# A change to a kernel

A Trainium2 kernel in Tile. Each change is traced through the code before it is run; then its result is given, and at the end why.

## The inputs

From the reference program:

~~~python
D_MODEL = 1024
BATCH = 1
SEQ = 2048
DEPTH = 2
N_EVEN = (DEPTH + 1) // 2
N_ODD = DEPTH // 2
NSA_HEADS = 8
NSA_KV_HEADS = 2
NSA_GROUP = NSA_HEADS // NSA_KV_HEADS
NSA_HEAD_DIM = 64
NSA_WIDTH = NSA_HEADS * NSA_HEAD_DIM
NSA_KV_WIDTH = NSA_KV_HEADS * NSA_HEAD_DIM
CMP_BLOCK = 32
CMP_STRIDE = 16
SLC_BLOCK = 64
SLC_TOPK = 8
WINDOW = 512
Q_BLOCK = 128
FORCE_BONUS = 1e4
NEG_INF = -1e30
SGU_GROUPS = 8
SGU_GROUP_DIM = 64
SGU_WIDTH = SGU_GROUPS * SGU_GROUP_DIM
SGU_CHUNK = 128
CONV_WIDTH = D_MODEL
CONV_KERNEL = 31
RMS_EPS = 1e-6
LN_EPS = 1e-5
EVEN_SPLIT_SIZES = (NSA_WIDTH, NSA_KV_WIDTH, NSA_KV_WIDTH, NSA_KV_WIDTH, NSA_KV_WIDTH,
                    NSA_KV_WIDTH, NSA_KV_WIDTH, 3 * NSA_HEADS, NSA_WIDTH,
                    SGU_WIDTH, SGU_WIDTH, SGU_WIDTH)
EVEN_IN_WIDTH = sum(EVEN_SPLIT_SIZES)
EVEN_MIX_WIDTH = NSA_WIDTH + SGU_WIDTH
kernel_name = "nsa_sgu_conformer_hybrid"
_first_inputs = setup_inputs
_narrow_inputs = setup_inputs
~~~

The reference program's inputs, by name, type and shape:

~~~text
x: float32 [1, 2048, 1024]
norm_pre: float32 [2, 1024]
norm_post: float32 [2, 1024]
even_w_in: float32 [1, 1024, 3352]
even_cmp_k_pe: float32 [1, 32, 64]
even_cmp_k_w1: float32 [1, 2048, 64]
even_cmp_k_w2: float32 [1, 64, 64]
even_cmp_v_pe: float32 [1, 32, 64]
even_cmp_v_w1: float32 [1, 2048, 64]
even_cmp_v_w2: float32 [1, 64, 64]
even_sgu_ln_g: float32 [1, 512]
even_sgu_ln_b: float32 [1, 512]
even_sgu_w: float32 [1, 8, 128, 128]
even_sgu_b: float32 [1, 8, 128]
even_w_out: float32 [1, 1024, 1024]
odd_w_in: float32 [1, 1024, 3072]
odd_dw_w: float32 [1, 31, 1024]
odd_dw_b: float32 [1, 1024]
odd_ln_g: float32 [1, 1024]
odd_ln_b: float32 [1, 1024]
odd_w_out: float32 [1, 1024, 1024]
~~~

## The kernel

This version passes the check below. Parts that the changes do not touch are left out, as marked.

~~~python
from contextlib import ExitStack
import concourse.bass as bass
import concourse.tile as tile
from concourse import mybir
from concourse.masks import make_identity
from concourse._compat import with_exitstack
F32 = mybir.dt.float32
F32R = mybir.dt.float32r
I32 = mybir.dt.int32
BF16 = mybir.dt.bfloat16
AF = mybir.ActivationFunctionType
ALU = mybir.AluOpType
AX = mybir.AxisListType
PSUM = bass.MemoryType.PSUM
DRAM = bass.MemoryType.DRAM
P = 128
S = 2048
D = 1024
KT = D // P
NT = S // P
HALF = 1024
NEG = -1e30
LOWEST = -3e38
PICKED = 1e30
TAPS = 31
RMS_EPS = 1e-6
# ... lines 27 to 32 stand in the diff
    def __getitem__(self, i):
        p, k, *rest = i
        return self.parts[k // 4][(p, k % 4, *rest)]
def merge(a, na, b, nb):
    ia = ib = 0
    while a is not None or b is not None:
        if b is None or (a is not None and ia * nb <= ib * na):
            if next(a, merge) is merge:
                a = None
            ia += 1
        else:
            if next(b, merge) is merge:
                b = None
            ib += 1
class Trunk:
    def __init__(self, ctx, tc, args):
        self.tc, self.nc, self.a, self.ctx = tc, tc.nc, args, ctx
        self.n = 0
        self.turns = 0
# ... lines 52 to 60 stand in the diff
    def split(self, hi, lo, src, hi_eng, lo_eng):
        if hi_eng is self.nc.scalar:
            self.nc.scalar.copy(hi, src)
        else:
            hi_eng.tensor_copy(hi, src)
        lo_eng.tensor_tensor(lo, src, hi.bitcast(F32), ALU.subtract)
    def rstd(self, pool, out, mean_sq, eps):
        v = self.nc.vector
        shape = list(out.shape)
        x = self.tile(pool, shape, F32, "rs_x", 2)
        i = self.tile(pool, shape, I32, "rs_i", 2)
        t = self.tile(pool, shape, F32, "rs_t", 2)
        v.tensor_scalar(x, mean_sq, eps, None, ALU.add)
        v.tensor_scalar(i, x.bitcast(I32), 1, None, ALU.logical_shift_right)
        v.tensor_scalar(out.bitcast(I32), i, -1, 0x5F3759DF, ALU.mult, ALU.add)
        v.tensor_scalar(x, x, -0.5, None, ALU.mult)
        for _ in range(3):
            v.tensor_tensor(t, out, out, ALU.mult)
            v.tensor_tensor(t, t, x, ALU.mult)
            v.scalar_tensor_tensor(out, t, 1.5, out, ALU.add, ALU.mult)
    def load_w(self, pool, pieces):
        nc = self.nc
        n = sum(p.shape[1] for p in pieces)
        raw = self.tile(pool, [P, KT, n], F32, "wraw", 1)
        o = 0
        for p in pieces:
            w = p.shape[1]
            nc.sync.dma_start(raw[:, :, o:o + w], p.rearrange("(k p) n -> p k n", p=P))
            o += w
        hi = self.tile(pool, [P, KT, n], F32R, "whi")
        lo = self.tile(pool, [P, KT, n], F32R, "wlo")
        self.split(hi, lo, raw, nc.scalar, nc.gpsimd)
        return hi, lo
    def dense_T(self, w, c0, hs):
# ... lines 95 to 97 left out
        for hhi, hlo in hs:
            o = self.tile(self.ps, [P, 512], F32, "A")
            for k in range(KT):
                wk = slice(c0, c0 + P)
                nc.tensor.matmul(o, whi[:, k, wk], hhi[:, k], start=(k == 0), stop=False)
                nc.tensor.matmul(o, whi[:, k, wk], hlo[:, k], start=False, stop=False)
                nc.tensor.matmul(o, wlo[:, k, wk], hhi[:, k], start=False, stop=(k == KT - 1))
            outs.append(o)
        return outs
    def dense_N(self, out, h, t0, w, c0, n):
# ... lines 108 to 110 left out
        for k in range(KT):
# ... lines 112 to 115 left out
            nc.tensor.matmul(out, hlo[:, k, t0:t0 + P], whi[:, k, c0:c0 + n],
                             start=False, stop=(k == KT - 1))
    def load_rows(self, pool, rows, tags=None, tag="xin", bufs=4):
        xs = []
        for j, r in enumerate(rows):
            if tags is None:
                x = self.tile(pool, [P, D], F32, tag, bufs)
            else:
                if j % 2 == 0:
                    pair = self.tile(pool, [P, 2, D], F32, tags[j // 2])
                x = pair[:, j % 2]
            self.nc.sync.dma_start(x, r)
            xs.append(x)
        return xs
    def normed_T(self, pool, xs, g, bufs, tags=("hhi", "hlo")):
        nc = self.nc
        n = 2 * KT // len(tags)
        parts = [self.tile(pool, [P, n, 512], F32R, t, bufs) for t in tags]
        hhi, hlo = parts if len(tags) == 2 else (Halves(parts[0:2]), Halves(parts[2:4]))
        ss = self.tile(pool, [P, 4], F32, "nss", 2)
        rs = self.tile(pool, [P, 4], F32, "nrs", 2)
        for j, x in enumerate(xs):
            junk = self.tile(pool, [P, D], BF16, "junk")
            nc.scalar.activation(junk, x, AF.Square, scale=1.0 / 32, accum_out=ss[:, j:j + 1])
        self.rstd(pool, rs, ss, RMS_EPS)
        for j, x in enumerate(xs):
            nc.vector.tensor_scalar(x, x, rs[:, j:j + 1], None, ALU.mult)
        for k in range(KT):
            pt = self.tile(self.ps, [P, 512], F32, "T", 2)
            for j in range(4):
                nc.tensor.transpose(pt[:, P * j:P * j + P], xs[j][:, P * k:P * k + P], self.ident)
            nc.scalar.activation(hhi[:, k], pt, AF.Copy, scale=g[:, k:k + 1])
            nc.vector.scalar_tensor_tensor(hlo[:, k], pt, g[:, k:k + 1], hhi[:, k].bitcast(F32),
                                           ALU.mult, ALU.subtract)
        return hhi, hlo
    def setup(self):
        nc, a = self.nc, self.a
        c = self.c = self.pool(self.ctx, "const")
        dr = self.dr = self.pool(self.ctx, "spill", 1, DRAM)
        self.q_d = dr.tile([2, 512, S], F32, name="q_d", tag="q_d")
        self.ksw_d = dr.tile([2, 256, S], F32, name="ksw_d", tag="ksw_d")
        self.vsw_d = dr.tile([S, 4, P], F32, name="vsw_d", tag="vsw_d")
        self.kvc_d = dr.tile([256, S], F32, name="kvc_d", tag="kvc_d")
        self.za_d = dr.tile([512, S], F32, name="za_d", tag="za_d")
        self.ab_d = dr.tile([D, S], F32, name="ab_d", tag="ab_d")
        self.x1_d = dr.tile([S, D], F32, name="x1_d", tag="x1_d")
# ... lines 162 to 169 left out
        self.gpre = c.tile([P, 2, KT], F32, name="gpre", tag="gpre")
    def load_gpre(self):
        for l in range(2):
            self.nc.sync.dma_start(self.gpre[:, l], self.a["norm_pre"][l].rearrange("(k p) -> p k", p=P))
    def setup_sgu(self, pool):
# ... lines 175 to 181 left out
        for q in range(2):
# ... lines 183 to 186 left out
            self.split(v(self.sw_hi), v(self.sw_lo), pt, nc.scalar, nc.vector)
# ... lines 188 to 193 left out
    def project(self, half):
        nc, a = self.nc, self.a
        W = a["even_w_in"][0]
# ... lines 197 to 201 left out
        wv = [self.load_w(self.wp, [col(C_V, 256)])]
# ... lines 203 to 205 left out
        hs = [self.normed_T(hp, x, self.gpre[:, 0], 2) for x in (x0, x1)]
        if half == 0:
            self.setup_sgu(hp)
        def plain_T(w, c0, dst):
            for c, o in enumerate(self.dense_T(w, c0, hs)):
# ... lines 211 to 213 left out
        def split_T(w, c0, dst, f, scale):
            for c, o in enumerate(self.dense_T(w, c0, hs)):
                hi = self.tile(hp, [P, 512], F32R, "sthi", 2)
                lo = self.tile(hp, [P, 512], F32R, "stlo", 2)
                s = slice(t0 + 512 * c, t0 + 512 * c + 512)
                nc.scalar.mul(hi, o, scale)
                nc.vector.scalar_tensor_tensor(lo, o, scale, hi.bitcast(F32), ALU.mult, ALU.subtract)
                nc.sync.dma_start(dst[0, f:f + P, s], hi.bitcast(F32))
                nc.sync.dma_start(dst[1, f:f + P, s], lo.bitcast(F32))
        gvs = [self.tile(hp, [P, 4, 512], F32, "gv", 2) for _ in range(2)]
        wv.append(self.load_w(self.wp, [col(C_V + 256, 256)]))
        for i, w in enumerate(wv):
            for t in range(8):
                o = self.tile(self.ps, [P, 512], F32, "A")
                self.dense_N(o[:, :256], hs[t // 4], P * (t % 4), w, 0, 256)
                nc.scalar.activation(gvs[t // 4][:, t % 4, 256 * i:256 * i + 256], o[:, :256],
                                     AF.Gelu_apprx_tanh)
        w = self.load_w(self.wp, [col(C_KC, 256)])
# ... lines 232 to 234 left out
        for c in range(2):
# ... lines 236 to 244 left out
            for t in range(4):
# ... lines 246 to 249 left out
                self.split(vhi[:, t], vlo[:, t], v, nc.scalar, nc.vector)
            halves.append((vhi, vlo))
            if c == 0:
                w = self.load_w(self.wp, [col(C_KS, P), col(C_KW, P)])
                for ty in range(2):
                    split_T(w, P * ty, self.ksw_d, P * ty, 1.0)
            for g in range(8):
                o = self.tile(self.ps, [P, 512], F32, "A")
                for n, (wt, vt) in enumerate(((self.sw_hi, vhi), (self.sw_hi, vlo), (self.sw_lo, vhi))):
# ... lines 259 to 263 left out
        w = self.load_w(self.wp, [col(C_VS, P), col(C_VW, P + 24)])
        for t in range(8):
            o = self.tile(self.ps, [P, 512], F32, "A")
            self.dense_N(o[:, :280], hs[t // 4], P * (t % 4), w, 0, 280)
            kt = half * 8 + t
            st = self.tile(hp, [P, 4, P], F32R, "vstage", 2)
            self.split(st[:, :, 0:64], st[:, :, 64:128], o[:, :256].rearrange("p (y d) -> p y d", d=64),
# ... lines 271 to 276 left out
        for i in range(2):
            w = self.load_w(self.wp, [col(C_Q + 256 * i, 256)])
# ... lines 279 to 281 left out
        for i in range(4):
            if i % 2 == 0:
                wu = self.load_w(self.wp, [col(C_U + P * i, 256)])
                wz = self.load_w(self.wp, [col(C_ZB + P * i, 256)])
            gu = []
            for c, o in enumerate(self.dense_T(wu, P * (i % 2), hs)):
                st = self.tile(hp, [P, 512], F32, "stage", 4)
                nc.scalar.activation(st, o, AF.Gelu_apprx_tanh)
                gu.append(st)
            for c, o in enumerate(self.dense_T(wz, P * (i % 2), hs)):
# ... lines 292 to 302 left out
                nc.sync.dma_start(self.ab_d[512 + P * i:512 + P * i + P, s:s + 512], st)
        for i in range(2):
            w = self.load_w(self.wp, [col(C_ZA + 256 * i, 256)])
            for j in range(2):
                f = 256 * i + P * j
                for c, o in enumerate(self.dense_T(w, P * j, hs)):
# ... lines 309 to 314 left out
    def compress(self, pool):
# ... lines 316 to 321 left out
        for ty, nm in enumerate(("k", "v")):
            w2 = self.tile(pool, [P, P], F32, "w2")
            nc.gpsimd.memset(w2, 0.0)
            pe = self.tile(pool, [P, 32], F32, "pe")
            for g in range(2):
                r = slice(64 * g, 64 * g + 64)
                nc.sync.dma_start(w2[r, r], a[f"even_cmp_{nm}_w2"][0])
                nc.sync.dma_start(pe[r, :], a[f"even_cmp_{nm}_pe"][0].rearrange("l d -> d l"))
            o = self.tile(self.ps, [P, 512], F32, "A")
            src = self.tile(pool, [P, S], F32, "vhi")
            nc.sync.dma_start(src, self.kvc_d[P * ty:P * ty + P, :])
            w1d = a[f"even_cmp_{nm}_w1"][0].rearrange("(l d) e -> d l e", d=64)
            for l in range(32):
                w1 = w1s[:, l // 8 % 2]
                if l % 8 == 0:
                    for g in range(2):
                        r = slice(64 * g, 64 * g + 64)
                        nc.sync.dma_start(w1[r, :, r], w1d[:, l:l + 8])
                blk = self.tile(pool, [P, P], F32, "blk", 3)
                nc.vector.tensor_scalar(blk[:, :nb], src[:, l:l + 16 * nb - 15:16], pe[:, l:l + 1], None, ALU.add)
                nc.tensor.matmul(o[:, :nb], w1[:, l % 8], blk[:, :nb], start=(l == 0), stop=(l == 31))
            hs = self.tile(pool, [P, P], F32, "hs")
# ... lines 344 to 346 left out
            nc.vector.tensor_tensor(hs[:, :nb], o[:, :nb], th[:, :nb], ALU.mult)
            o2 = self.tile(self.ps, [P, 512], F32, "A")
            if ty == 0:
                nc.tensor.matmul(o2[:, :nb], w2, hs[:, :nb], start=True, stop=True)
                for g in range(2):
                    r, q = slice(64 * g, 64 * g + 64), slice(64 - 64 * g, 128 - 64 * g)
# ... lines 353 to 355 left out
            else:
                nc.tensor.matmul(o2[:nb, :P], hs[:, :nb], w2, start=True, stop=True)
# ... lines 358 to 361 left out
    def attention_consts(self, c):
        nc = self.nc
        self.winm = c.tile([P, 640], F32, name="winm", tag="winm")
        nc.gpsimd.memset(self.winm, 0.0)
        nc.gpsimd.affine_select(out=self.winm[:, :P], in_=self.winm[:, :P], pattern=[[1, P]],
                                compare_op=ALU.is_gt, fill=NEG, base=0, channel_multiplier=-1)
        nc.gpsimd.affine_select(out=self.winm[:, 512:], in_=self.winm[:, 512:], pattern=[[-1, P]],
# ... lines 369 to 378 left out
        self.bonus = c.tile([P, NT, 32], F32, name="bonus", tag="bonus")
        nc.gpsimd.memset(self.bonus, 0.0)
        for u in range(2):
            r = slice(64 * u, 64 * u + 64)
            nc.gpsimd.affine_select(out=self.bonus[r], in_=self.bonus[r], pattern=[[2, NT], [-1, 32]],
                                    compare_op=ALU.is_ge, fill=NEG, base=u, channel_multiplier=0)
            flat = self.bonus[r].rearrange("p t j -> p (t j)")
            nc.gpsimd.memset(flat[:, 0::32], 1e4)
            nc.gpsimd.memset(flat[:, u::34], 1e4)
            nc.gpsimd.memset(flat[:, (u - 1) % 34::34], 1e4)
    def load_q(self, qt):
        nc, ap = self.nc, self.ap_
        hi = self.tile(ap, [P, 8, P], F32R, "qhi", 3)
        lo = self.tile(ap, [P, 4, P], F32R, "qlo", 3)
        src = self.q_d[:, :, P * qt:P * qt + P].rearrange("y (h d) t -> y d h t", d=64)
        for g in range(2):
            r = slice(64 * g, 64 * g + 64)
            nc.sync.dma_start(hi[r].bitcast(F32), src[0])
            nc.sync.dma_start(lo[r].bitcast(F32), src[1, :, 4 * g:4 * g + 4])
        return hi, lo
    def load_kv(self, c):
        nc = self.nc
        s = slice(512 * c, 512 * c + 512)
# ... lines 402 to 410 stand in the diff
        hi, lo = q
        rows = slice(64 * g, 64 * g + 64)
        nc.tensor.matmul(out, hi[:, 4 * g + r, :], K[:, g, ks], start=True, stop=False)
        nc.tensor.matmul(out, lo[rows, r, :], K[rows, g, ks], start=False, stop=True)
    def ttr(self, out, in0, mask, acc):
        self.nc.vector.tensor_tensor_reduce(out=out, in0=in0, in1=mask, scale=1.0, scalar=LOWEST,
                                            op0=ALU.add, op1=ALU.max, accum_out=acc)
    def stage_c(self, qt, g, q):
        nc, ap = self.nc, self.ap_
        Pc = self.tile(ap, [P, 4, P], F32, "Pc", 4)
        mx = self.tile(ap, [P, 4], F32, "cmx", 2)
        sm = self.tile(ap, [P, 4], F32, "csm", 2)
        o = self.tile(self.ps, [P, 4, P], F32, "A", 3)
        mask = self.cmpm[:, 120 - 8 * qt:248 - 8 * qt]
        for r in range(4):
            self.scores(o[:, r], q, g, r, self.Kc, slice(0, P))
        for r in range(4):
            self.ttr(Pc[:, r], o[:, r], mask, mx[:, r:r + 1])
        nc.vector.tensor_scalar(mx, mx, -1.0, None, ALU.mult)
        for r in range(4):
            nc.scalar.activation(Pc[:, r], Pc[:, r], AF.Exp, bias=mx[:, r:r + 1],
                                 accum_out=sm[:, r:r + 1])
        nc.vector.reciprocal(sm, sm)
        if qt == 0:
            nc.vector.tensor_scalar(sm, sm, self.rowok, None, ALU.mult)
        bm = None
        if qt >= 4:
# ... lines 438 to 454 left out
            nc.gpsimd.tensor_tensor(imp, imp, half[:, 1:33], ALU.add)
            nc.gpsimd.tensor_tensor(imp, imp, self.bonus[:, qt], ALU.add)
            nc.vector.max(top, imp)
            nc.vector.match_replace(out=imp, in_to_replace=top, in_values=imp, imm_value=PICKED)
            nc.vector.tensor_scalar(bm, imp, 1e29, NEG, ALU.is_lt, ALU.mult)
        for r in range(4):
            gt = self.gates[:, qt, 4 * g + r:4 * g + r + 1]
            nc.gpsimd.tensor_scalar(Pc[:, r], Pc[:, r], sm[:, r:r + 1], gt, ALU.mult, ALU.mult)
        return Pc, bm
    def stage_s(self, qt, g, pair, q, bm, out):
        nc, ap = self.nc, self.ap_
        mx = self.tile(ap, [P, 2, 2, 5], F32, "smx", 3)
        sm = self.tile(ap, [P, 2, 2], F32, "ssm", 3)
        nm = self.tile(ap, [P, 2, 2], F32, "nm", 3)
        nc.gpsimd.memset(mx, LOWEST)
        w0 = max(0, qt - 4) * P
        d0 = qt * P
        end = d0 + P
        Ps = [self.tile(ap, [P, S], F32, "Ps", 4) for _ in range(2)]
        Pw = [self.tile(ap, [P, 640], F32, "Pw", 4) for _ in range(2)]
        out.append((Ps, Pw))
# ... lines 476 to 494 stand in the diff
                        v = lambda t: t.rearrange("p (j k) -> p j k", k=64)
                        m = bm[:, s // 64:e2 // 64]
                        self.ttr(v(Ps[r][:, s:e2]), v(o[:, :e2 - s]),
                                 m[:, :, None].to_broadcast([P, (e2 - s) // 64, 64]),
                                 mx[:, r, 0, i:i + 1])
                    else:
                        self.ttr(Ps[r][:, s:e2], o[:, :e2 - s], self.winm[:, P:P + e2 - s],
                                 mx[:, r, 0, i:i + 1])
                    i += 1
                if e > d0:
                    self.ttr(Ps[r][:, d0:e], o[:, d0 - s:e - s], self.winm[:, 512:640],
                             mx[:, r, 0, i:i + 1])
                yield
            nc.vector.tensor_reduce(nm[:, r], mx[:, r], AX.X, ALU.max, negate=True)
            for b, (buf, n) in enumerate(((Ps[r], end), (Pw[r], end - w0))):
                nc.scalar.activation(buf[:, :n], buf[:, :n], AF.Exp, bias=nm[:, r, b:b + 1],
                                     accum_out=sm[:, r, b:b + 1])
            nc.vector.reciprocal(sm[:, r], sm[:, r])
            for b, (buf, n) in enumerate(((Ps[r], end), (Pw[r], end - w0))):
                gi = 8 * (b + 1) + 4 * g + h
                nc.gpsimd.tensor_scalar(buf[:, :n], buf[:, :n], sm[:, r, b:b + 1],
                                        self.gates[:, qt, gi:gi + 1], ALU.mult, ALU.mult)
            yield
    def stage_v(self, qt, g, pair, Pc, Ps, Pw):
        nc, ap = self.nc, self.ap_
# ... lines 520 to 528 stand in the diff
            n = 256 * len(two)
            pt = self.tile(self.ps, [P, 512], F32, "T", 4)
            for j, (ps, _) in enumerate(two):
                for r in range(2):
                    c = 256 * j + P * r
                    nc.tensor.transpose(pt[:, c:c + P], ps[r], self.ident)
            hi = self.tile(ap, [P, 512], F32R, "pth", 5)
            lo = self.tile(ap, [P, 512], F32R, "ptl", 5)
            self.turns += 1
            if self.turns % 5:
                self.split(hi[:, :n], lo[:, :n], pt[:, :n], nc.scalar, nc.vector)
            else:
                raw = self.tile(ap, [P, 512], F32, "ptr", 2)
                nc.scalar.copy(raw[:, :n], pt[:, :n])
                nc.scalar.copy(hi[:, :n], pt[:, :n])
                nc.gpsimd.tensor_tensor(lo[:, :n], raw[:, :n], hi[:, :n].bitcast(F32), ALU.subtract)
            return hi, lo
        LAG = 6
        ready = {}
        for i in range(0, len(items) + LAG, 2):
            if i < len(items):
                ready[i] = turn(i)
            i -= LAG
            if i >= 0:
                hi, lo = ready.pop(i)
                for j, (_, v) in enumerate(items[i:i + 2]):
                    c = slice(256 * j, 256 * j + 256)
                    nc.tensor.matmul(O, v, hi[:, c], start=(i + j == 0), stop=False)
                    nc.tensor.matmul(O, v, lo[:, c], start=False, stop=(i + j == len(items) - 1))
# ... lines 558 to 571 stand in the diff
                return
            qt, g, p = units[i]
            if p == 0:
                if g == 0:
                    while loaded[0] <= qt // 4:
                        self.load_kv(loaded[0])
                        loaded[0] += 1
                    q[qt] = self.load_q(qt)
                c[qt, g] = self.stage_c(qt, g, q[qt])
        front(0)
        front(2)
        prev = None
# ... lines 584 to 589 stand in the diff
            if prev is None:
                for _ in s:
                    pass
            else:
                pq = prev[0]
                n_v = (1 + pq + 1 + min(pq, 4) + 1 + 1) // 2 + 3
                merge(s, n_s, self.stage_v(*prev), n_v)
            prev = (qt, g, p, c[qt, g][0], *out[0])
        for _ in self.stage_v(*prev):
            pass
    def wout_pieces(self, W, raws, places, which=range(4), w=None):
        nc = self.nc
# ... lines 602 to 613 stand in the diff
        ys = []
        for n in range(2):
            y = self.tile(self.ps, [P, 512], F32, "A")
            for k in range(KT):
                wh, wl = (part[:, k % 4] for part in w[n, k // 4])
                nc.tensor.matmul(y, hhi[:, k], wh, start=(k == 0), stop=False)
                nc.tensor.matmul(y, hhi[:, k], wl, start=False, stop=False)
                nc.tensor.matmul(y, hlo[:, k], wh, start=False, stop=(k == KT - 1))
            ys.append(y)
            yield
        x = self.tile(pool, [P, D], F32, "x", 5)
        nc.sync.dma_start(x, resid)
        ss = self.tile(pool, [P, 2], F32, "oss", 2)
        rs = self.tile(pool, [P, 1], F32, "ors", 2)
        junk = self.tile(pool, [P, D], BF16, "junk")
        t = self.tile(pool, [P, D], F32, "yn")
        for n, y in enumerate(ys):
            nc.scalar.activation(junk[:, 512 * n:512 * n + 512], y, AF.Square, scale=scale / 32,
                                 accum_out=ss[:, n:n + 1])
        nc.vector.tensor_tensor(ss[:, 0:1], ss[:, 0:1], ss[:, 1:2], ALU.add)
        self.rstd(pool, rs, ss[:, 0:1], RMS_EPS)
        for n, y in enumerate(ys):
            c = slice(512 * n, 512 * n + 512)
            nc.vector.scalar_tensor_tensor(t[:, c], y, rs, gpost[:, c], ALU.mult, ALU.mult)
        nc.gpsimd.tensor_tensor(x, x, t, ALU.add)
        nc.sync.dma_start(write, x)
        yield x
    def load_gpost(self, l, scale):
        g = self.tile(self.lp, [P, D], F32, "gpost")
        self.nc.sync.dma_start(g, self.a["norm_post"][l:l + 1, :].to_broadcast([P, D]))
        if scale != 1.0:
            self.nc.vector.tensor_scalar(g, g, scale, None, ALU.mult)
        return g
    def chunk_tags(self, c):
# ... lines 648 to 676 stand in the diff
        m0 = half * P
        by_phase = lambda t, c: t[:, :, 64 * c:64 * c + 64].rearrange("q p m -> q m p")
        flat = lambda t: t.rearrange("q (m p) -> q m p", p=8)
        self.piece = getattr(self, "piece", 0)
        def load(pieces):
            i, self.piece = self.piece, self.piece + 1
            raw = self.tile(pool, [P, KT, 256], F32, "wraw")
            o = 0
            for p in pieces:
                w = p.shape[1]
                nc.sync.dma_start(raw[:, :, o:o + w], p.rearrange("(k p) n -> p k n", p=P))
                o += w
            where, tag = ((pool, "A"), (inner, "B"))[i % 2]
            hi = self.tile(where, [P, KT, 256], F32R, "whi" + tag)
            lo = self.tile(where, [P, KT, 256], F32R, "wlo" + tag)
            self.split(hi, lo, raw, nc.scalar, nc.gpsimd)
            return hi, lo
        def gated(k):
            w = load([W[:, i * D + P * k:i * D + P * k + P] for i in range(2)])
            yt = self.tile(pool, [P, 8, P], F32, "b4", 5)
            th = self.tile(pool, [P, 2, 512], F32, "b4", 5)
            for c, o in enumerate(self.dense_T(w, P, hs)):
                nc.scalar.activation(th[:, c], o, AF.Tanh, scale=0.5)
            for c, o in enumerate(self.dense_T(w, 0, hs)):
                nc.vector.scalar_tensor_tensor(by_phase(yt, c), flat(th[:, c]), 1.0, flat(o),
                                               ALU.add, ALU.mult)
            nc.sync.dma_start(self.y_d[P * k:P * k + P, :, m0:m0 + P], yt)
        def zgate(k):
            w = load([W[:, 2 * D + P * k:2 * D + P * k + 256]])
            st = [self.tile(pool, [P, 8, P], F32, "b4", 5) for _ in range(2)]
            for c in range(2):
                th = self.tile(pool, [P, 2, 512], F32, "b4", 5)
                for j in range(2):
                    o, = self.dense_T(w, P * j, hs[c:c + 1])
# ... lines 711 to 713 left out
                    yield
            for j in range(2):
                nc.sync.dma_start(self.z_d[P * (k + j):P * (k + j) + P, :, m0:m0 + P], st[j])
        for k in range(KT):
            gated(k)
            if conv and k:
                conv(k - 1)
        for k in range(0, KT, 2):
            yield from zgate(k)
    def load_hs(self):
        return [self.normed_T(self.lp, self.load_rows(self.lp, [self.x1_d[r:r + P, :] for r in range(s, s + 512, P)],
                                                      tag="x", bufs=5),
                              self.gpre[:, 1], 1, self.chunk_tags(c))
                for c, s in enumerate((HALF, HALF + 512))]
    def conv_setup(self, c):
# ... lines 729 to 736 left out
        dwr = self.tile(c, [P, KT, nq], F32, "dwr")
        for k in range(KT):
# ... lines 739 to 742 left out
    def conv_bias(self, pool, tmp):
        nc = self.nc
        b = self.tile(tmp, [P, KT], F32, "cb_in")
        nc.sync.dma_start(b, self.a["odd_dw_b"][0].rearrange("(k p) -> p k", p=P))
        out = self.tile(pool, [P, 8, KT], F32, "cb")
        o = self.tile(self.ps, [P, 512], F32, "A")
        for g in range(8):
            sel = self.tile(tmp, [P, 8, 16], F32, "cb_sel", 2)
            nc.vector.tensor_copy(sel, self.ident[:, None, 16 * g:16 * g + 16].to_broadcast([P, 8, 16]))
            nc.tensor.matmul(o[:, 8 * g:8 * g + 8], sel.rearrange("q p c -> q (p c)"), b, start=True, stop=True)
        nc.scalar.copy(out.rearrange("q g k -> q (g k)"), o[:, :64])
        self.cb = out
    def conv(self, pool, k):
# ... lines 756 to 763 left out
        self.split(wh, wl, wt, nc.vector, nc.vector)
# ... lines 765 to 768 left out
        raw = self.tile(pool, [P, 8, 260], F32, "yraw", 2)
        nc.gpsimd.memset(raw[:, :, 0:4], 0.0)
        for p in range(8):
            nc.sync.dma_start(raw[16 * p:16 * p + 16, :, 4:], by_row(self.y_d, p))
        hi = self.tile(pool, [P, 8, 260], F32R, "yhi")
        lo = self.tile(pool, [P, 8, 260], F32R, "ylo")
        for g2 in range(0, 8, 2):
            s2 = slice(g2, g2 + 2)
            self.split(hi[:, s2], lo[:, s2], raw[:, s2], nc.scalar, nc.vector)
            o = self.tile(self.ps, [P, 2, 256], F32, "A")
            for i in range(2):
# ... lines 780 to 785 left out
                for j in range(5):
                    s = slice(4 - j, 260 - j)
                    for w, y in ((ch, hi), (ch, lo), (cl, hi)):
                        nc.tensor.matmul(o[:, i], w[:, j], y[:, g, s], start=(n == 0), stop=(n == 14))
                        n += 1
                nc.scalar.activation(raw[:, g, 4:], o[:, i], AF.Identity, bias=self.cb[:, g, k:k + 1])
        for p in range(8):
            nc.sync.dma_start(by_row(self.yc_d, p), raw[16 * p:16 * p + 16, :, 4:])
    def layer1_consts(self):
        nc, a, pool = self.nc, self.a, self.lp
        cv = self.tile(pool, [P, 2, KT], F32, "cv")
        for i, nm in enumerate(("odd_ln_g", "odd_ln_b")):
            nc.sync.dma_start(cv[:, i], a[nm][0].rearrange("(k p) -> p k", p=P))
        self.hcv = self.tile(pool, [P, 2, KT], F32, "hcv")
# ... lines 800 to 805 left out
    def gated_norm(self, c, slots, hand):
        nc, pool = self.nc, self.lp
# ... lines 808 to 810 left out
        if c < 2:
            Y = [self.tile(pool, [P, 4, 256], F32, "x", 5) for _ in range(2)]
        else:
            y = self.tile(slots[0], [P, 8, 256], F32, slots[1])
            Y = [y[:, 0:4], y[:, 4:8]]
        h, p = c // 4, 2 * (c % 4)
        def load(dst, src, q):
            for i in range(4):
                r = P * (4 * q + i)
                nc.sync.dma_start(dst[:, i].rearrange("c (p m) -> c p m", p=2),
                                  src[r:r + P, p:p + 2, P * h:P * h + P])
# ... lines 822 to 828 left out
        for q in range(2):
            load(Y[q], self.yc_d, q)
        yield
# ... lines 832 to 835 left out
        yield
        sq = []
        for y in Y:
            v.tensor_tensor(y, y, wide(m), ALU.subtract)
            sq.append(b4())
            nc.scalar.activation(sq[-1], y, AF.Square)
        nc.gpsimd.tensor_tensor(sq[0], sq[0], sq[1], ALU.add)
        yield
        fold(sq[0])
        var = mean(sq[0])
        yield
        rs = self.tile(self.w2, [P, 256], F32, "lrs", 2)
# ... lines 848 to 850 left out
        yield
# ... lines 852 to 856 left out
        for q in range(2):
            load(zs[q], self.z_d, q)
        ts = []
        for q, y in enumerate(Y):
            v.tensor_tensor(y, y, wide(rs), ALU.mult)
            for i in range(4):
                k = 4 * q + i
                nc.scalar.activation(y[:, i], y[:, i], AF.Identity, scale=self.hcv[:, 0, k:k + 1],
                                     bias=self.hcv[:, 1, k:k + 1])
            ts.append(b4())
            nc.scalar.activation(ts[q], y, AF.Tanh)
        yield
        for y, t, z in zip(Y, ts, zs):
            v.scalar_tensor_tensor(y, t, 1.0, y, ALU.add, ALU.mult)
            nc.gpsimd.tensor_tensor(y, y, z, ALU.mult)
        yield
        hi, lo = (self.tile(pool, [P, KT, 256], F32R, f"h{2 * (c % 2) + i}") for i in range(2))
        for q, y in enumerate(Y):
            s = slice(4 * q, 4 * q + 4)
            self.split(hi[:, s], lo[:, s], y, nc.scalar, nc.gpsimd)
        hand[c] = hi, lo
        yield
    def out2(self, c, i, lhs, w, gpost):
        rows = lambda d: d.rearrange("(m p) d -> p m d", p=8)
        h, p = c // 4, 2 * (c % 4) + i
# ... lines 882 to 907 stand in the diff
            ln = [self.gated_norm(c, own[c], hand) for c in range(n)]
            places = [[(wp, f"w{i}h"), (wp, f"w{i}l")] for i in range(3)] + [[(lp, "whiA"), (lp, "wloA")]]
            zs = lambda: step(z)
            l = lambda c: c < n and step(ln[c])
            step(z, 4)
            l(0), zs(), l(0), zs(), l(0), l(1), l(1), zs()
            wout = lambda which, w=None: self.wout_pieces(self.a["odd_w_out"][0], [(lp, "wraw")] * 4, places, which, w)
            w = wout(range(3))
            l(0), l(1), zs(), l(0), l(1), zs(), l(0), l(1), zs(), l(0), l(1), zs()
            wout([3], w)
            gpost = self.load_gpost(1, 0.5)
            l(2), zs(), l(1), zs(), l(2), zs(), zs()
            l(0), l(2), l(2), l(3), l(3), l(4)
            for c in range(n):
                t = [self.out2(c, i, hand[c], w, gpost) for i in range(2)]
                step(t[0])
                l(c + 2)
                l(c + 1)
                l(c + 3)
                step(t[0])
                l(c + 2)
                step(t[0])
                step(t[1])
                l(c + 3)
                l(c + 2)
                step(t[1])
                l(c + 4)
                step(t[1])
                l(c + 5)
    def run(self):
        self.setup()
        mid = self.ctx.enter_context(ExitStack())
        c = self.pool(mid, "mid")
        self.Kc = c.tile([P, 2, P], F32R, name="Kc", tag="Kc")
        self.Vc = c.tile([P, 2, P], F32R, name="Vc", tag="Vc")
        self.gates = c.tile([P, NT, 24], F32, name="gates", tag="gates")
        with ExitStack() as ctx:
            self.ps = self.pool(ctx, "ps1", 4, PSUM)
            self.hp = self.pool(ctx, "hp")
            self.wp = self.pool(ctx, "wp", 2)
# ... lines 948 to 964 stand in the diff
        "odd_ln_b", "odd_w_out"]
@with_exitstack
def trunk_kernel(ctx: ExitStack, tc: tile.TileContext, args):
    Trunk(ctx, tc, args).run()
def kernel(**inputs):
    import numpy as np
    import concourse.bacc as bacc
    from concourse.bass_utils import run_bass_kernel_spmd
    nc = bacc.Bacc("TRN2", target_bir_lowering=False, num_devices=1)
    arrays, args = {}, {}
    for name in _INS:
        v = np.ascontiguousarray(inputs[name])
        arrays[f"in_{name}_dram"] = v
        args[name] = nc.dram_tensor(f"in_{name}_dram", v.shape, mybir.dt.from_np(v.dtype),
                                    kind="ExternalInput").ap()
    args["out"] = nc.dram_tensor("out_0_dram", (1, S, D), F32, kind="ExternalOutput").ap()
    with tile.TileContext(nc, schedule_with_timeline_sim=True) as tc:
        trunk_kernel(tc, args)
    r = run_bass_kernel_spmd(nc, [arrays], core_ids=[0])
    return r.results[0]["out_0_dram"]
~~~

## The check

Each version is built for the chip and then run in the instruction-level simulator with its race detector on. The run must end, and the outputs must be finite and agree with the reference within bounds. A version can fail by a data race, a semaphore race, a deadlock, NaN or inf, wrong values, a read of memory that it has not written, or a refusal by the build. The simulator fills memory that was never written with NaN and refuses most reads of bytes that still belong to an earlier tile. Tile gives a tile its slot at its first write; tiles of one tag take their slots in the order in which the code first writes them, while other ready work may be reordered; a deadlock over slots is found when the kernel is built.

## Change 1, to the kernel above

~~~diff
--- before.py
+++ after.py
@@ -27,6 +27,7 @@
 LN_EPS = 1e-5
 C_Q, C_KC, C_VC, C_KS, C_VS, C_KW, C_VW, C_G, C_ZA, C_U, C_V, C_ZB = (
     0, 512, 640, 768, 896, 1024, 1152, 1280, 1304, 1816, 2328, 2840)
+EARLY = 6
 class Halves:
     def __init__(self, parts):
         self.parts = parts
@@ -52,9 +53,11 @@
     def name(self, s):
         self.n += 1
         return f"{s}_{self.n}"
-    def pool(self, ctx, name, bufs=1, space=None):
+    def pool(self, ctx, name, bufs=1, space=None, side=None):
         kw = {} if space is None else {"space": space}
-        return ctx.enter_context(self.tc.tile_pool(name=name, bufs=bufs, **kw))
+        if side:
+            kw["side"] = side
+        return ctx.enter_context(self.tc.tile_pool(name=name, bufs=bufs, reuse_waits="tile", **kw))
     def tile(self, pool, shape, dt, tag, bufs=None):
         kw = {} if bufs is None else {"bufs": bufs}
         return pool.tile(shape, dt, name=self.name(tag), tag=tag, **kw)
@@ -402,9 +405,9 @@
         src = self.ksw_d[:, :, s].rearrange("x (y g d) t -> x g d y t", g=2, d=64)
         for g in range(2):
             r, q = slice(64 * g, 64 * g + 64), slice(64 - 64 * g, 128 - 64 * g)
-            nc.sync.dma_start(self.K[r, :, g, s].bitcast(F32), src[0, g])
-            nc.sync.dma_start(self.K[q, :, g, s].bitcast(F32), src[1, g])
-        nc.sync.dma_start(self.V[:, 4 * c:4 * c + 4].bitcast(F32),
+            nc.sync.dma_start(self.K[c][r, :, g].bitcast(F32), src[0, g])
+            nc.sync.dma_start(self.K[c][q, :, g].bitcast(F32), src[1, g])
+        nc.sync.dma_start(self.V[c].bitcast(F32),
                           self.vsw_d[s].rearrange("(k p) y d -> p k y d", p=P))
     def scores(self, out, q, g, r, K, ks):
         nc = self.nc
@@ -476,19 +479,19 @@
         for r in range(2):
             h = 2 * pair + r
             n = end - w0
-            step = n if n <= 512 else n // 2
-            for i, s in enumerate(range(w0, end, step)):
+            for i, c in enumerate(range(w0 // 512, qt // 4 + 1)):
+                s, e = max(w0, 512 * c), min(end, 512 * c + 512)
                 o = self.tile(self.ps, [P, 512], F32, "A", 3)
-                self.scores(o[:, :step], q, g, h, self.K[:, 1], slice(s, s + step))
+                self.scores(o[:, :e - s], q, g, h, self.K[c][:, 1], slice(s - 512 * c, e - 512 * c))
                 m0 = 640 - n + s - w0
-                self.ttr(Pw[r][:, s - w0:s - w0 + step], o[:, :step], self.winm[:, m0:m0 + step],
+                self.ttr(Pw[r][:, s - w0:e - w0], o[:, :e - s], self.winm[:, m0:m0 + e - s],
                          mx[:, r, 1, i:i + 1])
                 yield
             i = 0
             for s in range(0, end, 512):
                 e = min(s + 512, end)
                 o = self.tile(self.ps, [P, 512], F32, "A", 3)
-                self.scores(o[:, :e - s], q, g, h, self.K[:, 0], slice(s, e))
+                self.scores(o[:, :e - s], q, g, h, self.K[s // 512][:, 0], slice(0, e - s))
                 e2 = min(e, d0)
                 if e2 > s:
                     if qt >= 4:
@@ -520,9 +523,9 @@
         w0 = max(0, qt - 4)
         items = [([Pc[:, 2 * pair + r] for r in range(2)], self.Vc[:, g])]
         for k in range(w0, qt + 1):
-            items.append(([Pw[r][:, P * (k - w0):P * (k - w0) + P] for r in range(2)], self.V[:, k, 2 + g]))
+            items.append(([Pw[r][:, P * (k - w0):P * (k - w0) + P] for r in range(2)], self.V[k // 4][:, k % 4, 2 + g]))
         for k in range(qt + 1):
-            items.append(([Ps[r][:, P * k:P * k + P] for r in range(2)], self.V[:, k, g]))
+            items.append(([Ps[r][:, P * k:P * k + P] for r in range(2)], self.V[k // 4][:, k % 4, g]))
         O = self.tile(self.ps, [P, 256], F32, "O", 1)
         def turn(i):
             two = items[i:i + 2]
@@ -558,14 +561,21 @@
             yield
         f = 256 * g + P * pair
         hd = lambda t: t.rearrange("(h d) t -> d h t", d=64)
-        t = self.tile(ap, [64, 256], F32, "osum", 2)
+        late = (qt, g, pair) in self.units[-3:]
+        t = self.tile(self.w1p if late else ap, [64, 256], F32, "osum", 3 if late else 2)
         nc.scalar.copy(t, O[64:128, :])
         nc.vector.tensor_tensor(t, O[0:64, :], t, ALU.add)
-        nc.sync.dma_start(hd(self.ab_d[f:f + P, P * qt:P * qt + P]), t.rearrange("d (h t) -> d h t", t=P))
+        store = lambda: nc.sync.dma_start(hd(self.ab_d[f:f + P, P * qt:P * qt + P]),
+                                          t.rearrange("d (h t) -> d h t", t=P))
+        if late:
+            self.stores.append(store)
+        else:
+            store()
         yield
     def attention(self):
-        order = [*range(NT)]
+        order = [*range(1, NT, 2), *range(14, -1, -2)]
         units = [(qt, g, p) for qt in order for g in range(2) for p in range(2)]
+        self.units, self.stores = units, []
         q, c, loaded = {}, {}, [0]
         def front(i):
             if i >= len(units):
@@ -584,6 +594,10 @@
         for i, (qt, g, p) in enumerate(units):
             if p == 0:
                 front(i + 4)
+            if i == len(units) - EARLY:
+                early = self.wout_early()
+            if i >= len(units) - EARLY:
+                next(early, None)
             out = []
             n_s = 2 * (1 + (2 if qt >= 4 else 1) + (qt + 4) // 4)
             s = self.stage_s(qt, g, p, q[qt], c[qt, g][1], out)
@@ -602,12 +616,22 @@
         w = w if w else {}
         for i in which:
             n, h = divmod(i, 2)
-            raw = self.tile(*raws[i][:1], [P, 4, 512], F32, raws[i][1])
+            w[n, h] = [self.tile(pool, [P, 4, 512], F32R, tag) for pool, tag in places[i]]
+            pool, tag, *bufs = raws[i]
+            raw = self.tile(pool, [P, 4, 512], F32, tag, *bufs)
             nc.sync.dma_start(raw, W[512 * h:512 * h + 512, 512 * n:512 * n + 512]
                               .rearrange("(k p) n -> p k n", p=P))
-            w[n, h] = [self.tile(pool, [P, 4, 512], F32R, tag) for pool, tag in places[i]]
             self.split(*w[n, h], raw, nc.scalar, nc.gpsimd)
         return w
+    def wout_early(self):
+        nc = self.nc
+        self.w1 = {(0, h): [self.tile(self.w1p, [P, 4, 512], F32R, f"w{h}{p}") for p in "hl"] for h in range(2)}
+        for k in range(KT):
+            hi, lo = (t[:, k % 4] for t in self.w1[0, k // 4])
+            raw = self.tile(self.ap_, [P, 512], F32, "ptr", 2)
+            nc.sync.dma_start(raw, self.a["even_w_out"][0][P * k:P * k + P, 0:512])
+            self.split(hi, lo, raw, nc.scalar, nc.gpsimd)
+            yield
     def out_project(self, lhs, w, gpost, scale, resid, write):
         nc, pool = self.nc, self.lp
         hhi, hlo = lhs
@@ -648,29 +672,39 @@
         return [f"h{4 * c + i}" for i in range(4)]
     def out1(self, inner):
         nc, a, lp = self.nc, self.a, self.lp
-        w = self.wout_pieces(a["even_w_out"][0], [(lp, f"h{i}") for i in range(4, 8)],
-                             [[(inner, f"w{i}h"), (inner, f"w{i}l")] for i in range(4)])
-        gpost = self.load_gpost(0, 1.0)
-        hs, xs = [], []
-        for i in range(NT):
-            s = P * i
-            raw = self.tile(lp, [P, 12, P], F32, ("wraw", "whiA", "wloA")[(i + 2) % 3])
+        order = [5, 7, 6, 4, 1, 3, 2, 0, *range(8, NT)]
+        slots = ("wraw", "whiA", "wloA")
+        raws = {}
+        def load(n):
+            if n >= NT:
+                return
+            s = P * order[n]
+            raw = raws[n] = self.tile(lp, [P, 12, P], F32, slots[(n + 2) % 3])
             nc.sync.dma_start(raw[:, 0:8], self.ab_d[:, s:s + P].rearrange("(k p) t -> p k t", p=P))
             nc.sync.dma_start(raw[:, 8:12], self.za_d[:, s:s + P].rearrange("(k p) t -> p k t", p=P))
+        load(0)
+        load(1)
+        w = self.wout_pieces(a["even_w_out"][0], [(lp, f"h{i}") for i in range(4, 8)],
+                             [[(inner, f"w{i}h"), (inner, f"w{i}l")] for i in range(4)], (2, 3), self.w1)
+        for store in self.stores:
+            store()
+        gpost = self.load_gpost(0, 1.0)
+        hs, xs = {}, []
+        for n, i in enumerate(order):
+            s = P * i
+            load(n + 2)
+            raw = raws.pop(n)
             nc.vector.tensor_tensor(raw[:, 0:4], raw[:, 0:4], raw[:, 8:12], ALU.mult)
             lhs = [self.tile(lp, [P, KT, P], F32R, "b4", 5) for _ in range(2)]
             self.split(*lhs, raw[:, 0:8], nc.scalar, nc.vector)
-            if i in (4, 8):
-                tags = self.chunk_tags(len(hs))
-                norm = xs
-                xs = []
-            else:
-                norm = None
+            done = n in (4, 8)
+            if done:
+                first, norm, xs = min(i for i, _ in xs), [x for _, x in sorted(xs, key=lambda e: e[0])], []
             *_, x = self.out_project(lhs, w, gpost, 1.0, a["x"][0, s:s + P, :], self.x1_d[s:s + P, :])
-            xs.append(x)
-            if norm:
-                hs.append(self.normed_T(lp, norm, self.gpre[:, 1], 1, tags))
-        return hs
+            xs.append((i, x))
+            if done:
+                hs[first // 4] = self.normed_T(lp, norm, self.gpre[:, 1], 1, self.chunk_tags(first // 4))
+        return [hs[0], hs[1]]
     def layer1_in(self, inner, half, hs, conv=None):
         nc, a, pool = self.nc, self.a, self.lp
         W = a["odd_w_in"][0]
@@ -882,26 +916,27 @@
         tok = lambda d: rows(d)[p, P * h:P * h + P, :]
         ts = slice(P * i, P * i + P)
         return self.out_project([t[:, :, ts] for t in lhs], w, gpost, 0.5, tok(self.x1_d), tok(self.a["out"][0]))
-    def tail(self):
+    def tail(self, w1):
         with ExitStack() as ctx:
             self.ps = self.pool(ctx, "ps2", 6, PSUM)
             lp = self.lp = self.pool(ctx, "late")
             with ExitStack() as c1:
-                hs = self.out1(self.pool(c1, "o1"))
-            inner = self.pool(ctx, "l1")
+                hs = self.out1(self.pool(c1, "o1", side="right"))
+            w1.close()
+            inner = self.pool(ctx, "l1", side="right")
             self.layer1_consts()
             with ExitStack() as c2:
-                self.conv_bias(lp, self.pool(c2, "cbs"))
+                self.conv_bias(lp, self.pool(c2, "cbs", side="right"))
             for _ in self.layer1_in(inner, 0, hs):
                 pass
             c2 = ctx.enter_context(ExitStack())
-            cp = self.pool(c2, "conv")
+            cp = self.pool(c2, "conv", side="right")
             z = self.layer1_in(inner, 1, self.load_hs(), lambda k: self.conv(cp, k))
             step = lambda g, n=1: [next(g, None) for _ in range(n)]
             step(z, 2)
             self.conv(cp, KT - 1)
             c2.close()
-            wp = self.w2 = self.pool(ctx, "w2")
+            wp = self.w2 = self.pool(ctx, "w2", side="right")
             n = 8
             hand = {}
             own = [None] * 2 + [(lp, "wraw"), (inner, "whiB"), (inner, "wloB"), (lp, "h4"), (lp, "h5"), (lp, "wraw")]
@@ -948,17 +983,21 @@
             for half in range(2):
                 self.project(half)
             self.conv_setup(self.hp)
+        w1 = self.ctx.enter_context(ExitStack())
+        self.w1p = self.pool(w1, "w1", side="right")
         with ExitStack() as ctx:
             kv = self.pool(ctx, "kv")
-            self.K = kv.tile([P, 2, 2, S], F32R, name="K", tag="K")
-            self.V = kv.tile([P, NT, 4, P], F32R, name="V", tag="V")
+            self.K, self.V = {}, {}
+            for c in (3, 2, 0, 1):
+                self.K[c] = kv.tile([P, 2, 2, 512], F32R, name=f"K{c}", tag=f"K{c}")
+                self.V[c] = kv.tile([P, 4, 4, P], F32R, name=f"V{c}", tag=f"V{c}")
             with ExitStack() as c1:
                 self.ps = self.pool(c1, "psa", 4, PSUM)
                 self.ap_ = self.pool(c1, "attn")
                 self.attention_consts(self.ap_)
                 self.attention()
         mid.close()
-        self.tail()
+        self.tail(w1)
 _INS = ["x", "norm_pre", "norm_post", "even_w_in", "even_cmp_k_pe", "even_cmp_k_w1", "even_cmp_k_w2",
         "even_cmp_v_pe", "even_cmp_v_w1", "even_cmp_v_w2", "even_sgu_ln_g", "even_sgu_ln_b",
         "even_sgu_w", "even_sgu_b", "even_w_out", "odd_w_in", "odd_dw_w", "odd_dw_b", "odd_ln_g",
~~~

### Trace

1. The diff, hunk by hunk.
- `EARLY = 6` is a new module constant.
- `pool` gains `side` and passes `reuse_waits="tile"` to every pool.
- `load_kv`, `stage_s` and `stage_v` address K and V as dicts of 512-token chunks. The window scores are cut at chunk bounds.
- `stage_v` puts `osum` of the last three units in `w1p` (3 slots) and defers their stores to `self.stores`.
- `attention` reorders the query tiles to 1,3,..,15,14,12,..,0, and steps a generator `early`.
- `wout_pieces` takes destinations before raw. `wout_early` is new and writes `self.w1[(0,0)]` and `[(0,1)]`.
- `out1` has a new token order and `load` runs two ahead. It takes pieces 2 and 3 from `wout_pieces` and the others from `self.w1`.
- `tail(w1)` uses right-side pools and closes w1 after `out1`.
- `run` makes pool `w1` on the right, and K and V tiles with tags K0..K3 and V0..V3.

2. Chunked K. `load_kv(c)` writes `self.K[c][r, :, g]`, shape [64, 2, 512], which matches `src[0, g]` as d, y, t. The complementary rows q are also written, so all 128 partitions of both g are covered. `self.V[c]` is [P,4,4,128], matching 4 k-tiles of 4 by 128.

3. Are chunks loaded before use in the new order? The first qt is 1, and `while loaded[0] <= qt // 4` loads chunk 0. qt 5 loads chunk 1, 9 loads 2 and 13 loads 3. The descending evens need nothing new. front(0), front(2), then `front(i + 4)` reach each (qt, g) once, because p is 0 at even i. Each tag K0..K3 has one tile, so allocation order cannot block.

4. Window loop by hand.
- qt=1: w0=0, end=256, c=0, s=0, e=256, n=256, m0=384, mask 384:640.
- qt=7: w0=384, end=1024. c=0 gives 384:512 with K slice 384:512 and m0=0. c=1 gives 512:1024 with slice 0:512 and m0=128, mask 128:640.
- qt=4: w0=0, end=640, pieces 512 and 128.
- qt=15: w0=1408, end=2048. c=2 gives 128 columns and c=3 gives 512.
At most two pieces occur, mx has 5 columns, and each PSUM output is at most 512 fp32, one bank. The Pw columns are covered end to end. This is consistent.

5. Deferred stores. The last units are (0,0,0),(0,0,1),(0,1,0),(0,1,1). The last three share qt 0, so they touch ab_d columns 0:128. Could `load(0)` or `load(1)` read them early? order[0]=5 and order[1]=7 read columns 640:768 and 896:1024. Token tile 0 is order[7], loaded at n=5, after `for store in self.stores: store()`. Three osum tiles fit three slots, and w1p outlives the attention pool. Nothing is read ahead of its write.

6. `early`. At `i == len(units) - EARLY`, with 64 units, i = 58, the generator is made. `next(early, None)` then runs once for each of i = 58, 59, 60, 61, 62, 63, which is six steps. The generator body is `for k in range(KT)` with KT = D // P = 8 and one `yield` per k. The first next creates the four tiles and does k=0. The second does k=1, and so on, and the sixth does k=5 and stops at its yield.

7. Does anything step it further? After the loop the code is `for _ in self.stage_v(*prev): pass`, which drains only stage_v. `early` is a local of `attention`. `out1` uses `self.w1` but does not step `early`. The constant `EARLY` appears only in these two conditions. So k=6 and k=7 are never split into their slots.

8. Which bytes? `self.w1[0, k // 4]` with k % 4: k=6 is w1[(0,1)] column block 2 and k=7 is block 3. Each is 512 fp32 of hi and of lo. `wout_pieces(..., (2, 3), self.w1)` has divmod(2,2)=(1,0) and divmod(3,2)=(1,1), so it fills only (1,0) and (1,1). No writer exists for blocks 2 and 3 of w1h and w1l.

9. Who reads them? `out_project` runs n=0, k over range(8), with `wh, wl = (part[:, k % 4] for part in w[n, k // 4])`. At n=0, k=6 the matmul `nc.tensor.matmul(y, hhi[:, k], wh, ...)` streams block 2 of w1h. This happens on the first output tile, token tile 5, on every schedule. The tiles were first written at k=4, so they own slots, but these halves were never written under those names. They hold NaN fill or bytes of a tile from a projection-phase pool.

10. `out1` order. First four: 5,7,6,4. min is 4, so chunk 1 uses tags h4..h7. The next four (1,3,2,0) give chunk 0 and h0..h3. Raws in h6 and h7 are finished by their splits before `normed_T` takes them. x has 5 slots: four held plus the fifth of n=4, released by the norm. raw slots: load(0) wraw's third, load(3) the same slot, issued at n=1 after raw 0 was consumed in program order. No cycle appears.

11. Space in `out1`, bytes per partition:
- h tags 65536; wraw, whiA and wloA 24576; b4 20480; x 20480.
- gpost 4096, junk 2048, yn 4096, together 141312 with the above.
- o1 32768; w1 32768 + 3072.
The sum is 209920. ident and gpre, about 576, and small tags of roughly one KiB stay under about 208 KiB, though some constants are in lines left out. The attention phase, near 202 KiB, has left-out tags too. Neither total shows an overflow.

12. Right-side pools nest properly: w1, o1, close o1, close w1, then l1 with cbs, conv and w2 above it in turn. The left side closes attn, kv, mid, then opens late.

13. Gpsimd in `wout_early` subtracts from SBUF tiles only. raw in `ptr` has two slots, shared with stage_v's every-fifth turn, both first-written in code order. That is legal, since the Trainium skill's PSUM page bars GpSimd only from PSUM.

14. Weighing: the unfilled w1 blocks are certain and are met at the first output tile. The space margin is a lesser, unproven risk. The forecast is a read of unwritten or stale bytes in w[0,1], at k=6.

Verdict before the run: it reads memory that it has not written, or goes out of bounds (chance of passing: 4 in 100).

### Result

The version read memory that it had not written, or went out of bounds.

~~~text
RuntimeError: Attempt to read data for sbuf tensor w1h_3386_16091 (id: 2138) accessed memory that's potentially conflicting with
  - wlo_138_1177 (line 63, id: 95)
  - wlo_581_4819 (line 63, id: 390)
  - wlo_596_4945 (line 63, id: 401)
~~~

## Trying a fix

Steps 6 to 9 found this fault: w1h_3386_16091 is the `w1h` tile whose blocks 2 and 3 stay unwritten. The wlo tiles 138, 581 and 596 of `load_w` held those bytes before. A repair can supply eight steps of `wout_early`, one per k.

~~~diff
--- before.py
+++ after.py
@@ -28,5 +28,5 @@
 C_Q, C_KC, C_VC, C_KS, C_VS, C_KW, C_VW, C_G, C_ZA, C_U, C_V, C_ZB = (
     0, 512, 640, 768, 896, 1024, 1152, 1280, 1304, 1816, 2328, 2840)
-EARLY = 6
+EARLY = KT
 class Halves:
     def __init__(self, parts):
~~~

With 64 units the generator is now made at i = 56 and stepped at 56 to 63, once for each of the KT = 8 values of k, so all blocks of w0h, w0l, w1h and w1l are written before `out1`. No tag or slot is added, so space totals stay. Two more `ptr` tiles share two slots with `stage_v`, each finished by its own split. The remaining risk is a second fault hidden later, in `out1` or in the right-side pools. Chance of passing: 88 in 100.

The patched version passed the check.

The run confirms that eight steps of `wout_early` remove the refused read and that no second fault showed; the patched version was not run on a chip. The patch cures the fault, since all eight blocks now have a writer. It gives up no part of the change: the split of pieces 0 and 1 still lies among the last attention units. A drain of `early` after the unit loop in `attention` is another place to mend.

## Why change 1 failed

The rule is the check's stated one: most reads of bytes that still belong to an earlier tile are refused. Before the change `out1` called `wout_pieces` with the default `which=range(4)`, and each piece was split whole, so no block of the weights could lack a writer.

A chip would be harmed too: by the code, a quarter of the contraction (256 of 1024 rows) for output columns 0 to 511 would multiply leftover bytes instead of `even_w_out` (not run).

The trace in hindsight. The forecast before the first run was right. Steps 6 to 8 decided it, and step 9's "bytes of a tile from a projection-phase pool" is what the message shows.

Step 10 words one slot wrongly: `load(0)` takes `slots[2]`, which is `wloA`, and `wraw` goes to `load(1)`. Its point that `load(3)` reuses the slot of `load(0)` stands.

Step 11 rested partly on left-out constants and tags. The patched version, which differs only in `EARLY`, settles space, slot order in `out1`, the deferred stores and the right-side nesting for this check.

To carry over. When a change spreads writes over a generator that a loop advances by `next(g, None)`, count the calls against the yields and look for a final drain; too few calls leave the last blocks unwritten without an error from the generator.
